# A change to a kernel

A Trainium2 kernel in raw Bass. Each change is traced through the code before it is run; then its result is given, and at the end why.

## The inputs

From the reference program:

~~~python
D_MODEL = 1024
BATCH = 1
SEQ = 512
DEPTH = 2
MEM_LEN = 256
D_FF = 2816
FFN_RES = 0.5
EPS = 1e-6
MIX_W = D_MODEL
CONV_W = D_MODEL // 4
CONV_LEN = 3
HG_HEAD_DIM = 64
HG_W = 3 * D_MODEL // 8
HG_HEADS = HG_W // HG_HEAD_DIM
HG_EXP_CLIP = 80.0
RW_HEAD_DIM = 64
RW_W = MIX_W - CONV_W - HG_W
RW_HEADS = RW_W // RW_HEAD_DIM
RW_DECAY_RANK = 64
RW_A_RANK = 64
RW_G_RANK = 128
RW_PROJ = 3 * RW_W + RW_DECAY_RANK + RW_A_RANK + RW_G_RANK
RW_SPLITS = (RW_W, 2 * RW_W, 3 * RW_W, 3 * RW_W + RW_DECAY_RANK, 3 * RW_W + RW_DECAY_RANK + RW_A_RANK)
RW_DECAY_SCALE = 0.606531
RW_GN_EPS = 64e-5
CONV_PROJ = 3 * CONV_W
HG_PROJ = 4 * HG_W
IN_W = CONV_PROJ + HG_PROJ + RW_PROJ
CHUNK = 64
XA_HEADS = 4
XA_HEAD_DIM = D_MODEL // XA_HEADS
DEPTH_2 = 1
A_HEADS = 4
A_QK_DIM = 64
A_V_DIM = 2 * A_QK_DIM
B_HEADS = 4
B_HEAD_DIM = 64
DILATED_PATTERNS = ((128, 1), (512, 4), (2048, 16))
DILATED_BLK = 128
C_HEADS = 4
C_HEAD_DIM = 64
IDX_HEADS = 8
IDX_DIM = 64
TOPK_MAX = 256
def setup_inputs(seed=0):
    out = dict(first_inputs(seed))
    for name, value in second_inputs(seed + 1).items():
        if name != "x":
            out[name + "_2"] = value
    return out
def setup_inputs(seed=0):
    import zlib
    import numpy as np
    out = dict(_drawn_inputs(seed))
    spreads = {}
    factors = {'conv_b': 3.071,
     'hgrn_lb_logits': 6.726,
     'hgrn_norm': 4.168,
     'rwkv_k_k': 6.96,
     'rwkv_ln_w': 4.694,
     'xattn_norm': 8.0,
     'mem_norm': 7.561,
     'ffn2_norm': 3.686,
     'lam_q1_2': 5.905,
     'lam_k1_2': 5.002,
     'norm_mem_2': 5.256,
     'norm_memkv_2': 3.691,
     'conv_b_2': 11.724,
     'lam_q2_2': 3.824,
     'lam_k2_2': 3.001}
    for name, (base, spread) in spreads.items():
        noise = np.random.default_rng([zlib.crc32(name.encode()), seed]).standard_normal(out[name].shape)
        drawn = base * np.exp(spread * noise) if base else spread * noise
        out[name] = jnp.asarray(drawn.astype(out[name].dtype))
    for name, factor in factors.items():
        out[name] = (out[name] * factor).astype(out[name].dtype)
    return out
~~~

## The kernel

This version passes the check below. Parts that the changes do not touch are left out, as marked.

~~~python
from contextlib import ExitStack, contextmanager
import math
import numpy as np
import concourse.bass as bass
from concourse import mybir
F32 = mybir.dt.float32
F32R = mybir.dt.float32r
I32 = mybir.dt.int32
ALU = mybir.AluOpType
ACT = mybir.ActivationFunctionType
AX = mybir.AxisListType
P = 128
D = 1024
S = 512
# ... lines 15 to 19 left out
C = 64
NCH = S // C
# ... lines 22 to 31 left out
LEVELS = (1, 2, 4, 8, 16, 32)
U3 = 3 * S
# ... lines 34 to 87 left out
def stage(nc, *signals):
    with ExitStack() as held:
        sems = [held.enter_context(nc.semaphore(name)) for name in signals]
        with nc.Block(no_gpsimd_drain=True) as block:
            yield (block, *sems)
        first, last = min(s.num for s in sems), max(s.num for s in sems)
        nc.all_engine_barrier(sems_to_clear=range(first, last + 1))
def chain(engine, sem):
    count = [0]
    def link(instruction):
        instruction.then_inc(sem, 1)
        count[0] += 1
        engine.wait_ge(sem, count[0])
    return link
def flat(unit):
    return unit.rearrange("p a t -> p (a t)")
# ... lines 104 to 108 left out
class Core:
    def __init__(self, nc, held):
        self.nc = nc
        at = (nc.sbuf_base + 31) // 32 * 32
# ... lines 113 to 119 left out
        self.spare = sb("spare", [P, 2 * KD * S], at)
# ... lines 121 to 124 left out
        self.big = sb("big", [P, NT_MIX, S], at)
# ... lines 126 to 149 left out
        self.ps = held.enter_context(nc.psum_tensor("ps", [P, 8, 512], F32))
# ... lines 151 to 155 left out
        last = max(s.num for s in self.loaded)
# ... lines 157 to 159 left out
    def c(self, name):
        return self.const[:, CONST[name][0]:CONST[name][0] + CONST[name][1]]
# ... lines 162 to 169 left out
        self.rows, self.row0, self.width, self.n_slots = rows, row0, width, n_slots
# ... lines 171 to 189 left out
class Stream:
    def __init__(self, core, w, then, halved, parted, used):
        self.core, self.w, self.then = core, w, then
# ... lines 193 to 196 left out
        core.n_loaded = [self.base[j] + 16 * (full + (j < rest)) + (16 if then else 0) for j in range(SLOTS)]
        core.ahead = 1 if then else 0
    def sync(self, sp):
        core, w = self.core, self.w
# ... lines 201 to 217 left out
    def split_hi(self, act, i, j, first):
        core, width = self.core, self.w.width
# ... lines 220 to 223 left out
    def split_lo(self, dve, i, j, first):
        core, width = self.core, self.w.width
# ... lines 226 to 229 left out
        core = self.core
# ... lines 231 to 265 left out
        self.core, self.gain = core, gain
# ... lines 267 to 270 left out
        core = self.core
# ... lines 272 to 276 left out
        core = self.core
# ... lines 278 to 295 left out
        self.core = core
# ... lines 297 to 307 left out
def linear(core, w, k_tiles, finish, source=None, then=None, rhs=None, on="scalar", n_tok=S, sums=False):
# ... lines 309 to 317 left out
        def _(sp):
            stream.sync(sp)
# ... lines 320 to 344 left out
        def _(act):
            def square(i, j):
                act.wait_ge(out_done, i * SLOTS + (j + 1))
                act.activation(core.tail[:, j * S:(j + 1) * S],
                               core.resid[:, bass.ds(i * SLOTS + j, 1), :].rearrange("p a t -> p (a t)"),
                               ACT.Square).then_inc(squared, 1)
            mine = take(act) if on == "scalar" else square if sums else lambda i, j: None
            split = lambda i, j, first: stream.split_hi(act, i, j, first)
            with_source(act, w.n_slots, split, mine, source.scalar if source is not None else None)
        @block.vector
        def _(dve):
            split = lambda i, j, first: stream.split_lo(dve, i, j, first)
            mine = take(dve) if on == "vector" else lambda i, j: None
            with_source(dve, w.n_slots, split, mine, source.vector if source is not None else None)
# ... lines 359 to 364 left out
def into(dst, first=0):
# ... lines 366 to 374 left out
def natural_linear(core, w, x, tok_tiles, dst, then=None):
# ... lines 376 to 381 left out
        def _(sp):
            stream.sync(sp)
# ... lines 384 to 409 left out
        def _(dve):
            for g in range(groups):
                for j in range(SLOTS):
                    stream.split_lo(dve, g, j, g == 0)
def rms_norm(core, src, gain, n_tok=S, dst=None, parts=None):
# ... lines 415 to 418 left out
    with stage(nc, "squared", "summed", "rooted", "inverted", "scaled", "upper", "lower") as (
            block, squared, summed, rooted, inverted, scaled, upper, lower):
        @block.scalar
        def _(act):
            for k in range(KD):
                act.activation(sq[:, k * n_tok:(k + 1) * n_tok], src(k), ACT.Square).then_inc(squared, 1)
            act.wait_ge(summed, 1)
            act.activation(root, core.ps[:, 0, 0:n_tok], ACT.Sqrt, bias=core.eps(), scale=1.0 / D).then_inc(rooted, 1)
            if parts:
                for k in range(KD):
                    act.wait_ge(scaled, k + 1)
                    act.activation(parts[0][:, k, :], whole[:, k, :], ACT.Copy).then_inc(upper, 1)
        @block.tensor
        def _(pe):
            for k in range(KD):
                pe.wait_ge(squared, k + 1)
                last = pe.matmul(core.ps[:, 0, 0:n_tok], core.c("ones"), sq[:, k * n_tok:(k + 1) * n_tok],
                                 start=(k == 0), stop=(k == KD - 1))
            last.then_inc(summed, 1)
        @block.vector
        def _(dve):
# ... lines 440 to 442 left out
            for k in range(KD):
                to = whole[:, k, :] if parts else dst(k)
# ... lines 445 to 454 left out
        def _(act):
            for k in range(KD):
                act.activation(sq[:, k * S:(k + 1) * S], core.resid[:, k, :], ACT.Square).then_inc(squared, 1)
        @block.tensor
        def _(pe):
            for k in range(KD):
                pe.wait_ge(squared, k + 1)
                pe.matmul(core.ps[:, 7, :], core.c("ones"), sq[:, k * S:(k + 1) * S], start=(k == 0),
                          stop=(k == KD - 1))
# ... lines 464 to 469 left out
def gated_in(core, w, source=None, then=None):
# ... lines 471 to 479 left out
        def _(sp):
            stream.sync(sp)
        @block.tensor
        def _(pe):
            stream.multiply(pe, KD, x_parts(core), S,
                            lambda i, j: pe.wait_ge(whole_done, i * 2 + (j // 2 + 1 - 2)), ready)
        @block.scalar
        def _(act):
            def take(i, j):
                if j % 2:
                    return
                act.wait_ge(used, i * SLOTS + (j + 1))
                act.activation(gate[:, j // 2, :], core.ps[:, j, :], ACT.Silu).then_inc(gate_done, 1)
            with_source(act, w.n_slots, lambda i, j, first: stream.split_hi(act, i, j, first), take,
                        source.scalar if source is not None else None)
# ... lines 495 to 510 left out
def swiglu(core, w_in, w_out, layer, gain, scale, then, gate=gated_in):
# ... lines 512 to 521 left out
    ps = core.ps
# ... lines 523 to 613 left out
    linear(core, o, KD, onto(core, 1.0), Mixed(core), then, on="vector", sums=True)
# ... lines 615 to 631 left out
def to_token_major(core, moves):
    ps = core.ps
    n_moves = len(moves)
    with stage(core.nc, "turned", "copied_a", "copied_v") as (block, turned, copied_a, copied_v):
        @block.tensor
        def _(pe):
            for n, (src, _) in enumerate(moves):
                for q in range(4):
                    if n >= 2:
                        pe.wait_ge(copied_v if n % 2 else copied_a, 4 * (n // 2 - 1) + q + 1)
                    for m in range(3):
                        last = pe.transpose(ps[:, 4 * (n % 2) + q, m * P:(m + 1) * P], src(m, q),
                                            core.c("ident"))
                    last.then_inc(turned, 1)
        @block.scalar
        def _(act):
            for n in range(0, n_moves, 2):
                for q in range(4):
                    act.wait_ge(turned, 4 * n + q + 1)
                    act.activation(moves[n][1][:, q, :], ps[:, q, 0:384], ACT.Copy).then_inc(copied_a, 1)
        @block.vector
        def _(dve):
            for n in range(1, n_moves, 2):
                for q in range(4):
                    dve.wait_ge(turned, 4 * n + q + 1)
                    dve.tensor_copy(moves[n][1][:, q, :], ps[:, 4 + q, 0:384]).then_inc(copied_v, 1)
def half(h):
    return slice(C * h, C * h + C)
SYSTEMS = [(m, h, c) for m in range(3) for h in range(2) for c in range(NCH)]
def by_head(ps, base, m, h, c, n=1):
# ... lines 662 to 664 left out
def hgrn(core, layer):
    nc, ps, big = core.nc, core.ps, core.big
# ... lines 667 to 671 left out
    v_n, ke_n = (u[n].rearrange("p (q f) -> p q f", q=4) for n in (6, 7))
# ... lines 673 to 676 left out
    with stage(nc, "step_v", "step_a", "clipped", "exp_done", "soft", "ranged", "ln_done", "f_used", "kgate", "cum",
# ... lines 678 to 680 left out
        def _(dve):
# ... lines 682 to 696 left out
            for m in range(3):
                dve.tensor_tensor_scan(three(b)[:, m], core.c("runs"), three(t2)[:, m], 0.0, ALU.mult,
                                       ALU.add).then_inc(cum, 1)
# ... lines 700 to 712 left out
        def _(act):
# ... lines 714 to 722 left out
            act.activation(f, f, ACT.Sigmoid, scale=-1.0).then_inc(kgate, 1)
# ... lines 724 to 731 left out
    with stage(nc, "step", "gapped", "grown", "formed", "scored", "picked") as (
            block, step, gapped, grown, formed, scored, picked):
        @block.vector
        def _(dve):
            link = chain(dve, step)
            link(dve.memset(att, 0.0))
            def differences(n):
                size = LEVELS[n]
# ... lines 740 to 745 left out
            def form(n):
# ... lines 747 to 750 left out
                for side, x in ((1, q), (0, k)):
                    dve.tensor_tensor(cut(pair[n % 2])[:, :, side], cut(gap[n % 2])[:, :, side],
                                      cut(flat(x))[:, :, side], ALU.mult).then_inc(formed, 1)
            def pick(n):
                mask = core.c("eye") if n == 0 else core.c("lev")[:, (n - 1) * C:n * C]
# ... lines 756 to 773 left out
        def _(act):
            for n in range(len(LEVELS)):
                act.wait_ge(gapped, 2 * (n + 1))
                act.activation(gap[n % 2], gap[n % 2], ACT.Exp).then_inc(grown, 1)
# ... lines 778 to 794 left out
    with stage(nc, "inside", "added", "taken", "copied", "step", "carried", "crossed", "summed_v", "squared", "meant",
# ... lines 796 to 799 left out
        def _(pe):
            chunk_updates(pe, ps, added, ke_n, v_n)
            for m in range(3):
                if m == 2:
                    pe.wait_ge(taken, 2)
                chunk_outputs(pe, ps, inside, lambda m, h, c: [
                    (v_n[half(c % 2), c // 2, (2 * m + h) * C:(2 * m + h + 1) * C], att_of(att, m, h, c))], 4, [m])
            pe.wait_ge(carried, 1)
            pe.wait_ge(taken, 4)
# ... lines 809 to 817 left out
        def _(act):
            act.wait_ge(added, 1)
            take_updates(act, ps, kv, taken)
# ... lines 821 to 826 left out
            for m in range(3):
                act.wait_ge(meant, m + 1)
                act.activation(root[:, m, :], ps[:, m, :], ACT.Sqrt, bias=core.eps(), scale=1.0 / C).then_inc(rooted, 1)
        @block.vector
        def _(dve):
            link = chain(dve, step)
            link(dve.memset(state[:, 0, :], 0.0))
            dve.wait_ge(taken, 4)
            dv = dec.rearrange("p (m c) -> p m c", m=3)
            for c in range(NCH):
                s3 = lambda x: x.rearrange("p (m e) -> p m e", m=3)
                link(dve.tensor_tensor(s3(state[:, c + 1, :]), s3(state[:, c, :]),
                                       dv[:, :, c:c + 1].to_broadcast([P, 3, C]), ALU.mult))
                link(dve.tensor_tensor(state[:, c + 1, :], state[:, c + 1, :], kv[:, c, :], ALU.add))
            dve.engine_nop().then_inc(carried, 1)
            for m in range(3):
                dve.wait_ge(crossed, m + 1)
                dve.wait_ge(copied, m + 1)
                for h in range(2):
                    dve.tensor_tensor(o[half(h), m, :], o[half(h), m, :], ps[half(h), (2 * m + h + 2) % 8, :],
                                      ALU.add).then_inc(summed_v, 1)
# ... lines 848 to 850 left out
                dve.reciprocal(root[:, m, :], root[:, m, :]).then_inc(inverted, 1)
            for m in range(3):
                dve.wait_ge(inverted, m + 1)
                dve.scalar_tensor_tensor(core.y[:, 2 + m, :], o[:, m, :], core.v1("hgrn_norm", m), root[:, m, :],
                                         ALU.mult, ALU.mult).then_inc(scaled, 1)
            for m in range(3):
                dve.wait_ge(scaled, m + 1)
                dve.tensor_tensor(core.y[:, 2 + m, :], core.y[:, 2 + m, :], g[:, m, :], ALU.mult).then_inc(inverted, 1)
            dve.wait_ge(inverted, 6)
# ... lines 860 to 865 stand in the diff
            for h in range(2):
                for c in range(r, NCH, 2):
                    pairs = terms(m, h, c)
                    for n, (lhs, rhs) in enumerate(pairs):
                        last = pe.matmul(ps[half(h), (base + 2 * m + r) % 8, c // 2 * C:(c // 2 + 1) * C], lhs, rhs,
                                         start=(n == 0), stop=(n == len(pairs) - 1))
        last.then_inc(done, 1)
def copy_by_parity(act, ps, m, o, taken, base=0):
    dst = o[:, m, :].rearrange("p (q r t) -> p r q t", r=2, t=C)
    bank = (base + 2 * m) % 8
    act.activation(dst, ps[:, bank:bank + 2, 0:256].rearrange("p r (q t) -> p r q t", t=C), ACT.Copy).then_inc(taken, 1)
def chunk_updates(pe, ps, done, left, right):
    for r in range(2):
        for m in range(3):
            for h in range(2):
                for c in range(r, NCH, 2):
                    q = c // 2
                    at = slice((2 * m + h) * C, (2 * m + h + 1) * C)
                    last = pe.matmul(ps[half(h), 2 * r + q // 2, q % 2 * 192 + m * C:q % 2 * 192 + (m + 1) * C],
                                     left[half(r), q, at], right[half(r), q, at], start=True, stop=True)
    last.then_inc(done, 1)
def take_updates(act, ps, kv, taken):
    dst = kv.rearrange("p (b q r) f -> p b q r f", b=2, r=2)
    for bank in range(4):
        r, b = divmod(bank, 2)
        act.activation(dst[:, b, :, r, :], ps[:, bank, 0:384].rearrange("p (q f) -> p q f", q=2),
                       ACT.Copy).then_inc(taken, 1)
def state_outputs(pe, ps, done, state, q, base, tiles):
    for m in tiles:
        for h in range(2):
            for c in range(NCH):
                last = pe.matmul(ps[half(h), (base + 2 * m + h) % 8, c * C:(c + 1) * C], state[half(h), c, m * C:(m + 1) * C],
                                 q(m, h, c), start=True, stop=True)
        last.then_inc(done, 1)
def by_parity(ps, base, m, h, c):
    r = c % 2
    n = (h * 4 + c // 2) * 3 + m
    return ps[half(r), base + 3 * r + n // 8, n % 8 * C:(n % 8 + 1) * C]
def parity_banks(ps, r):
    return ps[half(r), 3 * r:3 * r + 3, :].rearrange("p b t -> p (b t)")
def rwkv(core, w2a2, g2, layer):
    nc, ps, big = core.nc, core.ps, core.big
    s = [core.scr[:, n, :] for n in range(9)]
    a = [flat(big[:, 3 * n:3 * n + 3, :]) for n in range(9)]
    spare = core.spare
# ... lines 911 to 913 left out
    p11 = big[:, RR:RG + 1, :]
# ... lines 915 to 917 left out
    ar = flat(big[:, 6:12, :]).rearrange("p (w m c t) -> p w m c t", w=2, m=3, c=NCH)
# ... lines 919 to 922 left out
    with stage(nc, "lora", "step", "mixed", "squashed", "low_rank", "opened", "lora_g") as (
            block, lora, step, mixed_done, squashed, low_rank, opened, lora_g):
        @block.sync
        def _(sp):
            sp.dma_start(lora_w[:, 0, :], w2a2[bass.ds(layer, 1)].rearrange("a p c -> (a p) c")).then_inc(lora, 16)
            sp.dma_start(lora_w[:, 1, :], g2[bass.ds(layer, 1)].rearrange("a p c -> (a p) c")).then_inc(lora_g, 16)
        @block.vector
        def _(dve):
# ... lines 931 to 933 left out
            for m in reversed(range(11)):
                dve.scalar_tensor_tensor(p11[:, m, :], mixed[:, m, :], core.v1("mu", m), p11[:, m, :], ALU.mult,
                                         ALU.add).then_inc(mixed_done, 1)
# ... lines 937 to 943 left out
        def _(act):
            act.wait_ge(mixed_done, 2)
            act.activation(big[half(0), RWA, :], big[half(0), RWA, :], ACT.Tanh).then_inc(squashed, 1)
            act.activation(big[:, RG, :], big[:, RG, :], ACT.Sigmoid).then_inc(squashed, 1)
# ... lines 948 to 954 left out
            for m in range(3):
                act.wait_ge(low_rank, m + 7)
                act.activation(three(g)[:, m], ps[:, (6 + m) % 8, :], ACT.Copy).then_inc(opened, 1)
        @block.tensor
        def _(pe):
# ... lines 960 to 968 left out
            for m in range(3):
                if m == 2:
                    pe.wait_ge(opened, 1)
                pe.matmul(ps[:, (6 + m) % 8, :], lora_w[:, 1, m * P:(m + 1) * P], big[:, RG, :], start=True,
                          stop=True).then_inc(low_rank, 1)
    with stage(nc, "step", "squared", "summed", "rooted", "rated", "bonus_sum", "shifted", "grown") as (
            block, step, squared, summed, rooted, rated, bonus_sum, shifted, grown):
        norm, prod, e_in, e_out, e_prev = s[0], s[1], s[2], s[3], s[8]
        @block.vector
        def _(dve):
            link = chain(dve, step)
# ... lines 980 to 983 left out
            for m in range(3):
                link(dve.tensor_scalar(three(prod)[:, m], three(gate_a)[:, m], -1.0, core.v1("k_a", m), ALU.add, ALU.mult))
            link(dve.scalar_tensor_tensor(k, prod, 1.0, k, ALU.add, ALU.mult))
# ... lines 987 to 1009 left out
        def _(pe):
            pe.wait_ge(squared, 1)
            for m in range(3):
                last = pe.matmul(ps[:, m, :], core.c("pair"), three(norm)[:, m], start=True, stop=True)
            last.then_inc(summed, 1)
            pe.wait_ge(rated, 1)
            for m in range(3):
                last = pe.matmul(ps[:, 3 + m, :], core.c("pair"), three(prod)[:, m], start=True, stop=True)
            last.then_inc(bonus_sum, 1)
        @block.scalar
        def _(act):
            act.wait_ge(summed, 1)
            act.activation(three(norm), ps[:, 0:3, :], ACT.Sqrt).then_inc(rooted, 1)
            act.wait_ge(shifted, 1)
            act.activation(e_in, cum_w, ACT.Exp).then_inc(grown, 1)
            act.activation(e_out, cum_w, ACT.Exp, scale=-1.0).then_inc(grown, 1)
            act.activation(e_prev, e_prev, ACT.Exp).then_inc(grown, 1)
# ... lines 1027 to 1052 stand in the diff
                                         chunks(b_hat)[half(h), m, c, :], start=True, stop=True)
# ... lines 1054 to 1143 stand in the diff
    u_all, y = s[8], a[5]
    head = lambda m, h: slice((2 * m + h) * C, (2 * m + h + 1) * C)
    with stage(nc, "made", "taken") as (block, made, taken):
        @block.tensor
        def _(pe):
            for r in range(2):
                for m in range(3):
                    for h in range(2):
                        for c in range(r, NCH, 2):
# ... lines 1153 to 1183 stand in the diff
        m3 = lambda t: t.rearrange("p (m e) -> p m e", m=3)
        held = lambda t, c: t.rearrange("p (h q f) -> p h q f", h=2, q=4)[half(c % 2), :, c // 2, :]
        @block.tensor
        def _(pe):
            for c in range(NCH):
                pe.wait_ge(s_done, c + 1)
                for h in range(2):
                    for m in range(3):
                        last = pe.matmul(ps[half(c % 2), h, m * C:(m + 1) * C],
# ... lines 1193 to 1203 left out
                for m in range(3):
                    for h in range(2):
                        last = pe.matmul(ps[half(h), 2, m * C:(m + 1) * C], b_n[half(c % 2), c // 2, head(m, h)],
                                         att_of(u_all, m, h, c), start=True, stop=True)
# ... lines 1208 to 1210 left out
                for m in range(3):
                    for h in range(2):
                        to = ps[half(h), 3, m * C:(m + 1) * C]
                        pe.matmul(to, att_of(u_all, m, h, c), att_of(rb, m, h, c), start=True, stop=False)
                        last = pe.matmul(to, v_n[half(c % 2), c // 2, head(m, h)], att_of(rk, m, h, c), start=False,
# ... lines 1216 to 1218 left out
        def _(act):
            for c in range(NCH):
                act.wait_ge(inside, c + 1)
                act.activation(chunks(y)[:, :, c, :], m3(ps[:, 3, 0:192]), ACT.Copy).then_inc(copied, 1)
        @block.vector
        def _(dve):
            link = chain(dve, step)
# ... lines 1226 to 1228 left out
            def add_crossed(c):
                dve.wait_ge(crossed, c + 1)
                dve.wait_ge(copied, c + 1)
                for h in range(2):
                    at = chunks(y)[half(h), :, c, :]
                    dve.tensor_tensor(at, at, m3(ps[half(h), 4 + 2 * (c % 2) + h, 0:192]),
                                      ALU.add).then_inc(summed_v, 1)
            for c in range(NCH):
                link(dve.tensor_tensor(kv[:, c, :], kv[:, c, :], state[:, c, :], ALU.add))
                dve.wait_ge(u_made, c + 1)
                dve.tensor_tensor(held(u_all, c), held(from_v, c), ps[half(c % 2), 0:2, 0:192], ALU.add).then_inc(u_done, 1)
# ... lines 1240 to 1243 left out
                dve.tensor_tensor(m3(state[:, c + 1, :]), m3(state[:, c + 1, :]),
                                  dv[:, :, c:c + 1].to_broadcast([P, 3, C]), ALU.mult).then_inc(s_done, 1)
                dve.wait_ge(s_done, c + 2)
            add_crossed(NCH - 1)
            dve.wait_ge(summed_v, 2 * NCH)
    with stage(nc, "meant", "centred", "squared", "var_sum", "rooted", "inverted", "scaled", "shifted", "gated") as (
# ... lines 1250 to 1253 left out
        def _(pe):
            for m in range(3):
                pe.matmul(ps[:, m, :], core.c("pair"), tile(y, m), start=True, stop=True).then_inc(meant, 1)
            for m in range(3):
                pe.wait_ge(squared, m + 1)
                pe.matmul(ps[:, 3 + m, :], core.c("pair"), sq[:, m], start=True, stop=True).then_inc(var_sum, 1)
        @block.scalar
        def _(act):
            for m in range(3):
                act.wait_ge(centred, m + 1)
                act.activation(sq[:, m], tile(y, m), ACT.Square).then_inc(squared, 1)
            for m in range(3):
                act.wait_ge(var_sum, m + 1)
                act.activation(root[:, m], ps[:, 3 + m, :], ACT.Sqrt, bias=core.eps(1), scale=1.0 / C).then_inc(rooted, 1)
        @block.vector
        def _(dve):
            for m in range(3):
                dve.wait_ge(meant, m + 1)
                dve.scalar_tensor_tensor(tile(y, m), ps[:, m, :], -1.0 / C, tile(y, m), ALU.mult,
                                         ALU.add).then_inc(centred, 1)
# ... lines 1274 to 1281 left out
            for m in range(3):
                dve.wait_ge(scaled, m + 1)
                dve.scalar_tensor_tensor(tile(y, m), tile(y, m), core.v1("ln_b", m), tile(bonus, m), ALU.add,
                                         ALU.add).then_inc(shifted, 1)
# ... lines 1286 to 1289 left out
A_HEADS, B_HEADS, C_HEADS, IDX = 4, 4, 4, 8
HEADS = A_HEADS + B_HEADS + C_HEADS
AQ, AK, BQ, BK, CQ, CK, IQ, VN, IK = 0, 4, 8, 10, 12, 14, 16, 20, 28
QT = S // P
def block2_small(core, lam_in, idx_in):
# ... lines 1295 to 1298 left out
    with stage(nc, "lam_in", "idx_in", "step", "prod", "summed", "exped", "keyed", "weighed", "taken", "joined") as (
            block, lam_there, idx_there, step, prod, summed, exped, keyed, weighed, taken, joined):
        @block.sync
        def _(sp):
            sp.dma_start(lam[0:64, 0:4], lam_in).then_inc(lam_there, 16)
            sp.dma_start(core.scr[:, 7, 0:KD * 72], idx_in).then_inc(idx_there, 16)
        @block.vector
        def _(dve):
            link = chain(dve, step)
            dve.tensor_tensor(core.spare[:, 0:KD * S], flat(core.x_hi[:, :, :]).bitcast(F32),
                              flat(core.x_lo[:, :, :]).bitcast(F32), ALU.add).then_inc(joined, 1)
# ... lines 1310 to 1318 left out
        def _(act):
            act.wait_ge(summed, 1)
            act.activation(lam[:, 6:8], core.ps[:, 0, 0:2], ACT.Exp).then_inc(exped, 1)
            act.wait_ge(keyed, 1)
            act.activation(core.big[:, IK, :], core.ps[:, 1, :], ACT.Copy).then_inc(taken, 1)
# ... lines 1324 to 1339 left out
def select_keys_and_bias(core, rel_bias, reach_rows, reach_flags, skewed):
    nc, ps = core.nc, core.ps
# ... lines 1342 to 1350 left out
    with stage(nc, "scored", "clipped", "added", "step", "maxed0", "maxed1", "maxed2", "out0", "out1", "out2",
# ... lines 1352 to 1355 left out
        def _(sp):
# ... lines 1357 to 1360 left out
            sp.dma_start(skewed, core.spare[:, 0:HEADS * REACH]).then_inc(kept, 16)
# ... lines 1362 to 1367 left out
        def _(pe):
            for n in range(n_parts):
# ... lines 1370 to 1372 left out
                pe.matmul(ps[:, n % 4, 0:(i + 1) * P], core.big[half(h % 2), IQ + h // 2, i * P:(i + 1) * P],
                          core.big[half(h % 2), IK, 0:(i + 1) * P], start=True, stop=True).then_inc(scored, 1)
# ... lines 1375 to 1377 left out
            for h in range(HEADS):
# ... lines 1379 to 1383 left out
                last.then_inc(made, 1)
        @block.scalar
        def _(act):
            for n in range(n_parts):
# ... lines 1388 to 1391 left out
                act.activation(part[:, n % 2, 0:(i + 1) * P], ps[:, n % 4, 0:(i + 1) * P], ACT.Relu,
                               scale=64 ** -0.5).then_inc(clipped, 1)
            for h in range(HEADS):
                act.wait_ge(made, h + 1)
                b = 4 + 2 * (h % 2)
                act.activation(spread[:, h, :], ps[:, b:b + 2, :].rearrange("p b x -> p (b x)")[:, 0:REACH],
                               ACT.Copy).then_inc(copied, 1)
        @block.vector
        def _(dve):
            link = chain(dve, step)
            for n in range(n_parts):
                i, h = 1 + n // IDX, n % IDX
                width = (i + 1) * P
# ... lines 1405 to 1411 left out
                else:
                    dve.scalar_tensor_tensor(work[:, i - 1, 0:width], part[:, n % 2, 0:width], weight,
                                             work[:, i - 1, 0:width], ALU.mult, ALU.add).then_inc(added, 1)
            dve.wait_ge(added, n_parts)
            for i in range(1, QT):
                at = work[:, i - 1, i * P:(i + 1) * P]
# ... lines 1418 to 1432 left out
def block2_attention(core):
    nc, ps, big = core.nc, core.ps, core.big
# ... lines 1435 to 1439 left out
    v_n = flat(big[:, VN:VN + 8, :]).rearrange("p (t f) -> p t f", t=QT)
# ... lines 1441 to 1450 left out
    with stage(nc, "scored", "biased", "topped", "exped", "inverted", "shared", "turned", "turned_out", "gathered",
# ... lines 1452 to 1455 left out
        def _(pe):
# ... lines 1457 to 1472 left out
            def gather(n):
# ... lines 1474 to 1477 left out
                at = h * P if h < 4 else (2 * A_HEADS + h - 4) * C
                to = ps[:, 6 + n % 2, 0:P] if h < 4 else ps[half(h % 2), 6 + n % 2, 0:P]
# ... lines 1480 to 1493 left out
        def _(dve):
            def turn_of(n, done):
# ... lines 1496 to 1501 left out
                if new:
                    h, i = new
                    width = (i + 1) * P
# ... lines 1505 to 1540 left out
        def _(act):
            def exps(n):
                h, i = units[n]
                width = (i + 1) * P
# ... lines 1545 to 1573 left out
        def _(act):
            act.activation(sq, out[:, 0:4, :], ACT.Square).then_inc(squared, 1)
            act.wait_ge(summed, 1)
            act.activation(sq, ps[:, 0:4, :], ACT.Sqrt, bias=core.eps(), scale=1.0 / P).then_inc(rooted, 1)
        @block.tensor
        def _(pe):
            pe.wait_ge(squared, 1)
            for h in range(4):
                last = pe.matmul(ps[:, h, :], core.c("ones"), sq[:, h, :], start=True, stop=True)
            last.then_inc(summed, 1)
        @block.vector
        def _(dve):
            link = chain(dve, step)
            dve.wait_ge(rooted, 1)
            link(dve.reciprocal(sq, sq))
            link(dve.tensor_scalar(core.small[:, 65:66], core.v2("subln", 0), 1.0 - LAM_INIT, None, ALU.mult))
            for h in range(4):
                link(dve.scalar_tensor_tensor(out[:, h, :], out[:, h, :], core.small[:, 65:66], sq[:, h, :], ALU.mult,
                                              ALU.mult))
def conv_gated_in(core, w, source, then, half_no):
# ... lines 1594 to 1596 left out
    with stage(nc, "halved", "parted", "used", "raw_in", "tap", "conv_done", "gate_done", "whole_done", "upper_done",
# ... lines 1598 to 1607 left out
        def _(sp):
            stream.sync(sp)
        @block.tensor
        def _(pe):
            stream.multiply(pe, KD, x_parts(core), S, lambda i, j: pe.wait_ge(raw_in, i * SLOTS + (j + 1 - SLOTS)),
                            ready)
# ... lines 1614 to 1626 left out
        def _(dve):
            def take(i, j):
                n = j // 2
                dve.wait_ge(raw_in, i * SLOTS + (j + 1))
                to = conv[:, j, :]
# ... lines 1632 to 1658 left out
        core = Core(nc, held)
        core.skewed = skewed
# ... lines 1661 to 1670 left out
        finish_out(core, out, raw=until <= 14)
# ... lines 1672 to 1675 left out
        def _(sp):
            for (dst, src), sem in zip(moves, there):
                sp.dma_start(dst, src).then_inc(sem, 16)
            if ahead is not None:
                for j in range(SLOTS):
                    ahead.load(core, sp, 0, j)
            for sem in there:
                sp.wait_ge(sem, 16)
    if ahead is not None:
        core.n_loaded = [n + 16 for n in core.n_loaded]
        core.ahead = 1
# ... lines 1687 to 1716 left out
        def _(act):
            act.wait_ge(shifted, L)
            act.activation(core.small[:, 8:8 + 3 * L], core.small[:, 8:8 + 3 * L], ACT.Exp).then_inc(exped, 1)
# ... lines 1720 to 1735 left out
    linear(core, mix_out, KD, onto(core, 1.0), Mixed(core), query, on="vector", sums=True)
# ... lines 1737 to 1773 left out
        def _(sp):
            sp.dma_start(out, core.resid[:, :, :]).then_inc(stored, 16)
            sp.wait_ge(stored, 16)
# ... lines 1777 to 1840 left out
~~~

## The check

Each version is built for the chip and then run in the instruction-level simulator with its race detector on. The run must end, and the outputs must be finite and agree with the reference within bounds. A version can fail by a data race, a semaphore race, a deadlock, NaN or inf, wrong values, a read of memory that it has not written, or a refusal by the build. The simulator fills memory that was never written with NaN and refuses most reads of bytes that still belong to an earlier tile.

## Change 1, to the kernel above

~~~diff
--- before.py
+++ after.py
@@ -860,6 +860,11 @@
 def att_of(att, m, h, c):
     at = ((h * 4 + c // 2) * 3 + m) * C
     return att[half(c % 2), at:at + C]
+def off_diagonal(act, core, buf, done):
+    for r in range(2):
+        act.activation(buf.rearrange("p (n r t) -> p n r t", n=24, r=2)[half(r), :, 1 - r],
+                       core.c("eye")[half(r), 0:1].unsqueeze(1).to_broadcast([C, 24, C]), ACT.Copy,
+                       scale=0.0).then_inc(done, 1)
 def chunk_outputs(pe, ps, done, terms, base=0, tiles=range(3)):
     for m in tiles:
         for r in range(2):
@@ -1027,26 +1032,29 @@
     v_n, k_n, b_n, a_n = (s[n].rearrange("p (q f) -> p q f", q=4) for n in range(4))
     to_token_major(core, [(tokens_of(three(v)), v_n), (tokens_of(three(k_hat)), k_n),
                           (tokens_of(three(b_hat)), b_n), (tokens_of(three(a_flat)), a_n)])
-    n_t, ka, rb, rk, inv = s[4], s[5], s[6], s[7], s[8]
-    inv_t = a[4]
+    ka, rb, rk, inv = s[5], s[6], s[7], s[8]
+    n_d, inv_td = spare[:, 0:2 * U3], flat(big[:, 18:24, :])
+    blocks = lambda buf: buf.rearrange("p (b m r t) -> p b m r t", b=8, m=3, r=2)
     wide = lambda w: ps[:, :, 0:384].rearrange("p b (m w t) -> p w b m t", m=3, w=2)[:, w]
     place = lambda buf: buf.rearrange("p (b m t) -> p b m t", b=8, m=3)
     many = lambda mask, n, k=None: mask.unsqueeze(1).unsqueeze(1).to_broadcast([P, n, k or 24 // n, C])
-    with stage(nc, "made", "masked", "inverse", "step") as (block, made, masked, inverse, step):
+    with stage(nc, "made", "masked", "masked_n", "inverse", "blank") as (
+            block, made, masked, masked_n, inverse, blank):
         hv = lambda buf, h: place(buf)[:, 4 * h:4 * h + 4]
         @block.tensor
         def _(pe):
             for n, lhs in enumerate((b_hat, k_hat)):
                 for h in range(2):
                     if n:
-                        pe.wait_ge(masked, 2 * (h + 1))
+                        pe.wait_ge(masked_n, 2 * (h + 1))
+                        pe.wait_ge(masked, h + 1)
                     for m in range(3):
                         for c in range(NCH):
                             last = pe.matmul(by_head(ps, 0, m, h, c, 2), chunks(lhs)[half(h), m, c, :],
                                              ar[half(h), :, m, c], start=True, stop=True)
                     last.then_inc(made, 1)
             for h in range(2):
-                pe.wait_ge(masked, 6)
+                pe.wait_ge(masked, 4)
                 for m in range(3):
                     for c in range(NCH):
                         last = pe.matmul(by_head(ps, 0, m, h, c), ar[half(h), 0, m, c],
@@ -1054,90 +1062,108 @@
                 last.then_inc(made, 1)
         @block.vector
         def _(dve):
-            link = chain(dve, step)
-            for n, (from_a, from_r) in enumerate(((n_t, rb), (ka, rk))):
+            for n, (from_a, from_r) in enumerate(((None, rb), (ka, rk))):
                 for h in range(2):
                     dve.wait_ge(made, 2 * n + h + 1)
-                    dve.tensor_tensor(hv(from_a, h), wide(0)[:, 4 * h:4 * h + 4], many(core.c("before"), 4, 3),
-                                      ALU.mult).then_inc(masked, 1)
+                    if n:
+                        dve.tensor_tensor(hv(from_a, h), wide(0)[:, 4 * h:4 * h + 4], many(core.c("before"), 4, 3),
+                                          ALU.mult).then_inc(masked, 1)
+                    else:
+                        for r in range(2):
+                            dve.tensor_tensor(blocks(n_d)[half(r), 4 * h:4 * h + 4, :, r],
+                                              wide(0)[half(r), 4 * h:4 * h + 4],
+                                              many(core.c("before"), 4, 3)[half(r)], ALU.mult).then_inc(masked_n, 1)
                     dve.tensor_tensor(hv(from_r, h), wide(1)[:, 4 * h:4 * h + 4], many(core.c("upto"), 4, 3),
                                       ALU.mult).then_inc(masked, 1)
+                if n == 0:
+                    dve.wait_ge(masked_n, 4)
+                    for r in range(2):
+                        dve.tensor_tensor(blocks(inv_td)[half(r), :, :, r], blocks(n_d)[half(r), :, :, r],
+                                          many(core.c("lev")[:, 0:C], 8)[half(r)], ALU.mult).then_inc(inverse, 1)
+                    for r in range(2):
+                        dve.wait_ge(inverse, r + 1)
+                        to = blocks(inv_td)[half(r), :, :, r]
+                        dve.tensor_tensor(to, to, many(core.c("eye"), 8)[half(r)], ALU.add).then_inc(inverse, 1)
             for h in range(2):
                 dve.wait_ge(made, 5 + h)
                 inv_q = inv.rearrange("p (b n t) -> p b n t", b=4, n=6)[:, 2 * h:2 * h + 2]
                 dve.tensor_tensor(inv_q, ps[:, 2 * h:2 * h + 2, 0:384].rearrange("p b (n t) -> p b n t", t=C),
                                   many(core.c("odd"), 2, 6), ALU.mult).then_inc(inverse, 1)
-            dve.wait_ge(masked, 8)
-            dve.tensor_tensor(place(inv_t), place(n_t), many(core.c("lev")[:, 0:C], 8), ALU.mult).then_inc(inverse, 1)
-            dve.wait_ge(inverse, 2)
+            dve.wait_ge(inverse, 6)
             inv_q = inv.rearrange("p (b n t) -> p b n t", b=4, n=6)
-            dve.tensor_tensor(inv_q, inv_q, many(core.c("eye"), 4), ALU.add).then_inc(step, 1)
-            dve.wait_ge(inverse, 3)
-            dve.tensor_tensor(place(inv_t), place(inv_t), many(core.c("eye"), 8), ALU.add).then_inc(step, 1)
-            dve.wait_ge(step, 2)
+            dve.tensor_tensor(inv_q, inv_q, many(core.c("eye"), 4), ALU.add).then_inc(inverse, 1)
+            dve.wait_ge(inverse, 7)
+        @block.scalar
+        def _(act):
+            off_diagonal(act, core, n_d, blank)
+            off_diagonal(act, core, inv_td, blank)
     sizes = LEVELS[1:]
     n_merge = len(sizes)
-    xs = [a[5], a[7]]
+    x_d = flat(big[:, 12:18, :])
     with stage(nc, "blank", "made_x", "took_x", "made_t", "took_t", "made_tt", "took_tt") as (
             block, blank, made_x, took_x, made_t, took_t, made_tt, took_tt):
         columns = lambda t, side, size: t.rearrange("p (k s t) -> p k s t", s=2, t=size)[:, :, side]
-        gain = lambda r, place: ps[half(r), 4 * r + 2 * place:4 * r + 2 * place + 2, :].rearrange(
-            "p b t -> p (b t)")[:, 0:12 * C]
-        def products(pe, r, place, lhs, rhs, side, size, done):
-            for m in range(3):
+        gain = lambda h, place: ps[:, 4 * h + 2 * place:4 * h + 2 * place + 2, :].rearrange("p b t -> p (b t)")
+        in_half = lambda t, h, n: t[:, 12 * h * n:12 * (h + 1) * n]
+        def products(pe, h, place, lhs, rhs, width, side, size, done):
+            for n in range(12):
+                at = gain(h, place)[:, n * width // 2:(n + 1) * width // 2]
+                last = pe.matmul(at.rearrange("p (k t) -> p k t", t=size), in_half(lhs, h, P)[:, n * P:(n + 1) * P],
+                                 columns(in_half(rhs, h, width)[:, n * width:(n + 1) * width], side, size), start=True,
+                                 stop=True)
+            last.then_inc(done, 1)
+        @block.tensor
+        def _(pe):
+            for n, size in enumerate(sizes):
                 for h in range(2):
-                    for c in range(r, NCH, 2):
-                        n = (h * 4 + c // 2) * 3 + m
-                        last = pe.matmul(gain(r, place)[:, n * 32:(n + 1) * 32].rearrange("p (k t) -> p k t", t=size),
-                                         att_of(lhs, m, h, c), columns(att_of(rhs, m, h, c), side, size), start=True,
-                                         stop=True)
-            last.then_inc(done, 1)
-        @block.tensor
-        def _(pe):
+                    if n:
+                        pe.wait_ge(took_tt, 2 * n - 1 + h)
+                    products(pe, h, 1, n_d, inv, C, 0, size, made_x)
+                for h in range(2):
+                    pe.wait_ge(took_x, 2 * (2 * n + h + 1))
+                    if n < n_merge - 1:
+                        products(pe, h, 0, inv_td, x_d, P, 0, size, made_t)
+                for h in range(2):
+                    pe.wait_ge(blank, 2 + 2 * n + h + 1)
+                    if n < n_merge - 1:
+                        pe.wait_ge(took_t, 2 * (2 * n + h + 1))
+                    products(pe, h, 1, x_d, inv_td, P, 1, size, made_tt)
+        @block.scalar
+        def _(act):
+            off_diagonal(act, core, x_d, blank)
             for n, size in enumerate(sizes):
-                x = xs[n % 2]
-                for r in range(2):
-                    if n:
-                        pe.wait_ge(took_tt, 2 * n - 1 + r)
-                    products(pe, r, 0, n_t, inv, 0, size, made_x)
-                for r in range(2):
-                    pe.wait_ge(took_x, 2 * n + r + 1)
-                    if n < n_merge - 1:
-                        products(pe, r, 1, inv_t, x, 0, size, made_t)
-                pe.wait_ge(blank, n + 1)
-                for r in range(2):
-                    if n < n_merge - 1:
-                        pe.wait_ge(took_t, 2 * n + r + 1)
-                    products(pe, r, 0, x, inv_t, 1, size, made_tt)
-        @block.scalar
-        def _(act):
-            for n, size in enumerate(sizes):
-                if n >= 2:
-                    act.wait_ge(made_tt, 2 * (n - 1))
-                zeros = core.c("eye")[:, 0:1].unsqueeze(1).to_broadcast([P, U3 // 2 // size, size])
-                act.activation(columns(xs[n % 2], 1, size), zeros, ACT.Copy, scale=0.0).then_inc(blank, 1)
+                for h in range(2):
+                    act.wait_ge(made_x, 2 * n + h + 1)
+                    act.activation(columns(in_half(x_d, h, P), 1, size),
+                                   core.c("eye")[:, 0:1].unsqueeze(1).to_broadcast([P, U3 // 2 // size, size]),
+                                   ACT.Copy, scale=0.0).then_inc(blank, 1)
         @block.vector
         def _(dve):
             for n, size in enumerate(sizes):
                 mask = core.c("low")[:, n * 32:(n + 1) * 32].rearrange("p (k t) -> p k t", t=size).unsqueeze(1)
-                for r in range(2):
-                    dve.wait_ge(made_x, 2 * n + r + 1)
-                    dve.tensor_tensor(xs[n % 2][half(r), :].rearrange("p (n k s t) -> p n k s t", n=24, s=2,
-                                                                      t=size)[:, :, :, 0],
-                                      gain(r, 0).rearrange("p (n k t) -> p n k t", n=24, t=size),
-                                      mask[half(r)].to_broadcast([C, 24, 32 // size, size]), ALU.mult).then_inc(took_x, 1)
+                for h in range(2):
+                    dve.wait_ge(made_x, 2 * n + h + 1)
+                    for r in range(2):
+                        to = in_half(x_d, h, P).rearrange("p (n r k s t) -> p n r k s t", n=12, r=2, s=2, t=size)
+                        dve.tensor_tensor(to[half(r), :, r, :, 0],
+                                          gain(h, 1)[half(r), 0:6 * C].rearrange("p (n k t) -> p n k t", n=12, t=size),
+                                          mask[half(r)].to_broadcast([C, 12, 32 // size, size]),
+                                          ALU.mult).then_inc(took_x, 1)
                 if n < n_merge - 1:
-                    for r in range(2):
-                        dve.wait_ge(made_t, 2 * n + r + 1)
-                        to = columns(inv[half(r), :], 0, size)
-                        dve.tensor_tensor(to, to, gain(r, 1).rearrange("p (k t) -> p k t", t=size),
-                                          ALU.add).then_inc(took_t, 1)
-                for r in range(2):
-                    dve.wait_ge(made_tt, 2 * n + r + 1)
-                    to = columns(inv_t[half(r), :], 1, size)
-                    dve.tensor_tensor(to, to, gain(r, 0).rearrange("p (k t) -> p k t", t=size),
+                    for h in range(2):
+                        dve.wait_ge(made_t, 2 * n + h + 1)
+                        for r in range(2):
+                            to = in_half(inv, h, C).rearrange("p (n k s t) -> p n k s t", n=12, s=2,
+                                                              t=size)[half(r), :, :, 0]
+                            dve.tensor_tensor(to, to, gain(h, 0)[:, 0:12 * C].rearrange(
+                                "p (n r k t) -> p n r k t", n=12, r=2, t=size)[half(r), :, r], ALU.add).then_inc(took_t, 1)
+                for h in range(2):
+                    dve.wait_ge(made_tt, 2 * n + h + 1)
+                    to = columns(in_half(inv_td, h, P), 1, size)
+                    dve.tensor_tensor(to, to, gain(h, 1)[:, 0:12 * C].rearrange("p (k t) -> p k t", t=size),
                                       ALU.add).then_inc(took_tt, 1)
-    q1, from_v = a[6], a[7]
+    q1, from_v = a[4], s[4]
+    inverse_t = lambda m, h, c: blocks(inv_td)[half(c % 2), 4 * h + c // 2, m, c % 2]
     from_state = spare[:, 0:U3]
     state = spare[:, U3:U3 + 9 * 192].rearrange("p (c f) -> p c f", c=9)
     kv = a[8].rearrange("p (c f) -> p c f", c=NCH)
@@ -1153,31 +1179,29 @@
                             last = pe.matmul(by_parity(ps, 0, m, h, c), att_of(ka, m, h, c),
                                              v_n[half(r), c // 2, head(m, h)], start=True, stop=True)
                 last.then_inc(made, 1)
+            pe.wait_ge(taken, 2)
+            for n in range(24):
+                last = pe.matmul(ps[:, n // 8, n % 8 * C:(n % 8 + 1) * C], inv_td[:, n * P:(n + 1) * P],
+                                 q1[:, n * C:(n + 1) * C], start=True, stop=True)
+            last.then_inc(made, 1)
+            for m in range(3):
+                if m:
+                    pe.wait_ge(taken, 3)
+                chunk_outputs(pe, ps, made, lambda m, h, c: [
+                    (a_n[half(c % 2), c // 2, head(m, h)], inverse_t(m, h, c))], 6, [m])
+            pe.wait_ge(taken, 6)
+            chunk_updates(pe, ps, made, k_n, v_n)
+        @block.scalar
+        def _(act):
             for r in range(2):
-                pe.wait_ge(taken, r + 1)
-                for m in range(3):
-                    for h in range(2):
-                        for c in range(r, NCH, 2):
-                            last = pe.matmul(by_parity(ps, 0, m, h, c), att_of(inv_t, m, h, c), att_of(q1, m, h, c),
-                                             start=True, stop=True)
-                last.then_inc(made, 1)
-            for m in range(3):
-                if m:
-                    pe.wait_ge(taken, 2 + m)
-                chunk_outputs(pe, ps, made, lambda m, h, c: [
-                    (a_n[half(c % 2), c // 2, head(m, h)], att_of(inv_t, m, h, c))], 6, [m])
-            pe.wait_ge(taken, 7)
-            chunk_updates(pe, ps, made, k_n, v_n)
-        @block.scalar
-        def _(act):
-            for n, dst in enumerate((q1, from_v)):
-                for r in range(2):
-                    act.wait_ge(made, 2 * n + r + 1)
-                    act.activation(dst[half(r), :], parity_banks(ps, r), ACT.Copy).then_inc(taken, 1)
-            for m in range(3):
-                act.wait_ge(made, 5 + m)
+                act.wait_ge(made, r + 1)
+                act.activation(q1[half(r), :], parity_banks(ps, r), ACT.Copy).then_inc(taken, 1)
+            act.wait_ge(made, 3)
+            act.activation(from_v, ps[:, 0:3, :].rearrange("p b t -> p (b t)"), ACT.Copy).then_inc(taken, 1)
+            for m in range(3):
+                act.wait_ge(made, 4 + m)
                 copy_by_parity(act, ps, m, three(from_state), taken, 6)
-            act.wait_ge(made, 8)
+            act.wait_ge(made, 7)
             take_updates(act, ps, kv, taken)
     with stage(nc, "step", "u_made", "u_done", "s_made", "s_done", "crossed", "inside", "copied", "summed_v") as (
             block, step, u_made, u_done, s_made, s_done, crossed, inside, copied, summed_v):
~~~

### Trace

1. The diff in order.
   - New `off_diagonal` on ScalarE: two zero-writes per call into the opposite-parity 64-column blocks of a [128, 3072] buffer, each incrementing `done`.
   - Names: `n_t` (s[4]) becomes `n_d = spare[:, 0:3072]`; `inv_t` (a[4]) becomes `inv_td` (big 18:24).
   - First stage: semaphore `step` dropped, `masked_n` and `blank` added; PE waits and DVE order changed; ScalarE blanks `n_d` and `inv_td`.
   - Merge stage: `xs` becomes one `x_d` (big 12:18); matmuls become K=128, M=128 per chunk pair; PSUM is divided by `h`; ScalarE blanks `x_d`.
   - Third stage: `q1` is a[4], `from_v` is s[4]; 24 pair matmuls; `taken` and `made` renumbered.

2. Shapes of `off_diagonal`. `"p (n r t) -> p n r t"` with n=24, r=2 gives t=64. The slice `[half(r), :, 1 - r]` is [64, 24, 64], and the broadcast of `eye[half(r), 0:1]` is [C, 24, C]. The input is finite and the scale 0.0, so zeros land. `blocks` uses (b m r t) = 8·3·2·64 = 3072, with the same column order. DVE writes parity r in half r and ScalarE writes parity 1-r, so the bytes are disjoint. The buffer shapes hold.

3. First-stage counts. For n=0, `masked_n` reaches 2 and `masked` 1 after h=0, then 4 and 2 after h=1. PE asks for `masked_n` 2(h+1) and `masked` h+1, which match. For n=1, `masked` reaches 4 after h=0 and 6 after h=1. The third products need the h=0 readers of `ps` gone, and `pe.wait_ge(masked, 4)` names the h=0 pair; `inv_q` reads only banks 0-3 over both h, the banks of that pair.

4. `inverse`: two `lev` products give 1, 2; two `eye` adds give 3, 4, each after `dve.wait_ge(inverse, r + 1)`; the `odd` products give 5, 6; then the wait for 6, the add to 7 and the wait for 7. ScalarE/VectorE queues are strict FIFO, so these counts name the intended increments. `masked_n` 4 stands before the first read of `n_d` by DVE.

5. Does the first stage leave `n_d` off-diagonals ready? PE does not read `n_d` or `inv_td` there; their first matmul reads are in the next stage, after the `nc.all_engine_barrier` of `stage`. Whether `b_hat`, `k_hat` or the bonus occupy big 18:24 or the first 3072 columns of `spare` is set on left-out lines.

6. Merge stage, PSUM. `gain(h, place)` is banks 4h+2·place and the next one. `made_x` uses place 1: 12 pieces of 32 columns = 384, inside one bank. `made_t` uses place 0: 12 pieces of 64 = 768, eight per 512-column bank, so none straddles. `made_tt` returns to place 1 after `took_x` has read it. For n=0, `took_x` is 2 after h=0 and 4 after h=1, matching `2 * (2 * n + h + 1)`. For n=1, PE's `took_tt` wait is 1+h, matching the two increments of n=0. For n=4, the waits for `took_tt` 7+h fit the eight increments of n=0..3; `made_t` and its `took_t` wait are skipped together.

7. `x_d` reuse between iterations. ScalarE rewrites side 1 for n=1 after `act.wait_ge(made_x, 2 * n + h + 1)`. That matmul follows `made_tt` of n=0 on PE, and the Trainium skill's TensorE page says MATMULs start and complete in program order, so the old `x_d` reads are done. DVE's side-0 writes wait on the same count and are disjoint from ScalarE's side 1. Removing the second `xs` buffer is covered.

8. First use of `x_d`. `off_diagonal(act, core, x_d, blank)` writes every off-diagonal block, both sides, bringing `blank` to 2. Who reads those bytes first? PE, in `products(pe, h, 0, inv_td, x_d, P, 0, size, made_t)` at n=0, h=0. The rhs is `columns(in_half(rhs, h, width)[:, n * width:(n + 1) * width], side, size)` with width 128 and all 128 partitions. At size 2 that is columns 0-1, 4-5, ... of each 128-wide block, for both parities. Partitions 0-63 of columns 64-127, off-diagonal, are included.

9. Which wait stands before that read? Only `pe.wait_ge(took_x, 2 * (2 * n + h + 1))`, that is `took_x` >= 2. `took_x` comes from DVE, which waited on `made_x`, which at n=0 PE issues with no wait at all (`if n:` skips). Nothing in the chain PE → DVE → PE passes through ScalarE. DVE writes only `to[half(r), :, r, :, 0]`, the diagonal blocks, so it does not supply those bytes either.

10. Could the `blank` wait close it? `pe.wait_ge(blank, 2 + 2 * n + h + 1)` stands in the third h loop, after both `made_t` products. Its first value, 3, covers `off_diagonal`, but too late. Nor did the preceding stage blank `x_d`: its ScalarE body has only `n_d` and `inv_td`. The barrier precedes ScalarE's write, so it orders nothing here. The removed code also waited on `blank` after `made_t`, but its reads were `columns(att_of(rhs, m, h, c), side, size)`, side 0 of each chunk's own half, while its ScalarE wrote side 1 only; the block form widened both footprints. For h=1 the same gap exists. From n=1 on, the `blank` waits of n=0 already cover it.

11. Consequence. ScalarE's write and TensorE's read of big 12:18 are unordered at n=0. If the read went first, stale values from a[4]/a[5] would enter `inv` through `took_t`. In practice ScalarE probably finishes early, since it begins at stage start, but no semaphore makes it so.

12. Third stage. `taken` 1, 2 are the `q1` copies, then the pair matmuls into banks 0-2 give `made` 3; `taken` 3 frees banks 0-3 for m=1, 2; m=0 uses 6, 7. `made` 4, 5, 6 match `4 + m`, `taken` 6 precedes `chunk_updates`, and `made` 7 precedes `take_updates`. `from_state` overwrites `n_d`, dead after the merge stage.

13. Weighing: counts, banks and shapes hold. The fault that the printed lines establish is the initial blanking of `x_d`, unordered with the first `made_t` matmuls. A race detector should report this from the missing ordering, whichever access runs first in time. Live buffers behind left-out lines are a lesser unknown. The forecast is a data race in SBUF between ScalarE and TensorE.

Verdict before the run: it fails with a data race (chance of passing: 6 in 100).

### Result

The version failed with a data race.

~~~text
RaceCondition: Single-core race (core 0)
WRITE(big_55) without proper synchronization with prior op WRITE(big_55) which is Activation instruction #237, but this WRITE is only synchronized with Activation instructions through #236.
Prior Instruction I-5007 : ACT Activation out=[dt.float32@big_55_set+6208:[[14848, 64], [128, 24], [1, 64]]] in=[dt.float32@const_65_set+384:[[1824, 64], [0, 24], [0, 64]], 0, 0, 0] func=ActivationFunctionType.Copy  update:S[blank]++1
Current Instruction I-5010 : ACT Activation wait:S[made_x]>=1 out=[dt.float32@big_55_set+6146:[[14848, 128], [4, 384], [1, 2]]] in=[dt.float32@const_65_set+384:[[1824, 128], [0, 384], [0, 2]], 0, 0, 0] func=ActivationFunctionType.Copy  update:S[blank]++1
~~~

## Trying a fix

The message pairs two ScalarE writes. Prior I-5007, offset 6208 = 12·512 + 64, is the r=0 write of `off_diagonal(act, core, x_d, blank)`: 64 partitions, the second 64 columns of each 128. Current I-5010, offset 6146, is the first side-1 blanking at size 2, over all 128 partitions. They share bytes. Its only wait, `made_x` >= 1, comes from TensorE, which at n=0 waits for nothing from ScalarE before those products; queue order does not count as completion. The added `off_diagonal` call set this off. Steps 8 to 11 found the same missing completion wait against TensorE, but missed this pair. ScalarE must see `blank` 2 before its loop, which also orders increment 3 after that wait; TensorE needs `blank` 2 before the first `made_t` products. Later blankings are ordered through TensorE's `blank` waits and `made_x`.

~~~diff
--- before.py
+++ after.py
@@ -1122,4 +1122,5 @@
                 for h in range(2):
                     pe.wait_ge(took_x, 2 * (2 * n + h + 1))
+                    pe.wait_ge(blank, 2)
                     if n < n_merge - 1:
                         products(pe, h, 0, inv_td, x_d, P, 0, size, made_t)
@@ -1132,4 +1133,5 @@
         def _(act):
             off_diagonal(act, core, x_d, blank)
+            act.wait_ge(blank, 2)
             for n, size in enumerate(sizes):
                 for h in range(2):
~~~

Both waits are met by the two increments of `off_diagonal`, which wait for nothing, so no cycle arises. Increment 3 now follows the ScalarE wait, so `blank` 2 names exactly those writes, and the old counts from 3 on keep their meaning. PSUM reuse and the later `x_d` rewrites trace as ordered. What remains is a live buffer behind left-out lines under `n_d`, `inv_td` or `s[4]`, or a later fault that the stop hid; a pass is likely. Chance of passing: 85 in 100.

The patched version passed the check.

The run confirms that the two waits together remove the reported race and that no later fault shows in this check; the patched version was not run on a chip. The patch orders the reported writes and the read found in steps 8 to 10, and keeps the change whole. The reported writes both store zero, so for them `act.wait_ge(blank, 2)` only answers the check; `pe.wait_ge(blank, 2)` closes the gap through which TensorE could read stale bytes. It gives up the overlap of the first blanking and the first `made_t` products with `off_diagonal`. From n=1 on, `pe.wait_ge(blank, 2)` adds no order. Neither wait was tested alone.

## Why change 1 failed

The rule comes from the message: a later overlapping write on ScalarE needs a wait that reaches its earlier one, or an explicit drain. Before the change, `xs[n % 2]` was rewritten only after `made_tt`, which PE issued behind its `blank` wait.

On a chip the reported pair is harmless: both instructions store zero (scale 0.0), so either order leaves the same bytes. The PE gap could let stale bytes in, though ScalarE starts early (not run).

The trace in hindsight. The outcome was reached by a wrong cause: the pair named in step 13, "a data race in SBUF between ScalarE and TensorE", is not the one reported. The deciding overlap, side-1 blanking over `off_diagonal` at n=0, was never tested; step 7 began ScalarE's rewrites at n=1. Steps 8 to 10 found a second gap that the code supports, and the patched version closes it with `pe.wait_ge(blank, 2)`. Step 11 overstates its consequence: the off-diagonal blocks of `inv_td` are zero, so finite stale bytes in the off-diagonal blocks of `x_d` reach only PSUM blocks that the `took_t` adds, which read `half(r)` with parity `r`, never take; only NaN or inf there could enter `inv`. The recounted semaphore values in steps 3, 4, 6 and 12 hold. Step 3's banks lean on the left-out `by_head`; step 5's doubt about live buffers is settled by the pass of the patched version.

To carry over. When a one-off clear is put before a loop that clears part of the same buffer, check that a wait that reaches the clear's completion, directly or through another engine, stands before the next overlapping write or read, the clearing engine's own included (for its own, an explicit drain serves too).
